# A change to a kernel

A Trainium2 kernel in Tile. Each change is traced through the code before it is run; then its result is given, and at the end why.

## The inputs

From the reference program:

~~~python
D_MODEL = 2048
BATCH = 1
SEQ = 256
DEPTH = 1
CHUNK = 64
H_A = 8
DK_A = 128
DV_A = 128
D_A = H_A * DK_A
H_B = 8
DH_B = 128
D_B = H_B * DH_B
N_PAST_CHUNKS = 8
BAND = N_PAST_CHUNKS + 1
REL_FUTURE = CHUNK - 1
REL_PAST = 2 * CHUNK - 1
N_REL = REL_FUTURE + REL_PAST + 1
D_FF = -(-8 * D_MODEL // (3 * 256)) * 256
N_IN = 4 * D_A + 3 * D_B + 2 * D_MODEL
EPS = 1e-6
kernel_name = "hybrid_hgrn2_chunkattn_gated_block"
_drawn_inputs = setup_inputs
def setup_inputs(seed: int = 0) -> dict:
    key = jax.random.key(seed)
    ks = jax.random.split(key, 16)
    f32 = jnp.float32
    def nrm(k, shape, scale):
        return jax.random.normal(k, shape, f32) * scale
    return {
        "x": nrm(ks[0], (BATCH, SEQ, D_MODEL), 1.0),
        "w_in": nrm(ks[1], (DEPTH, D_MODEL, N_IN), D_MODEL ** -0.5),
        "b_gate": nrm(ks[2], (DEPTH, 2 * D_MODEL), 0.02),
        "norm_mix": 1.0 + nrm(ks[3], (DEPTH, D_MODEL), 0.02),
        "norm_ffn": 1.0 + nrm(ks[4], (DEPTH, D_MODEL), 0.02),
        "hgrn_lb_logits": nrm(ks[5], (DEPTH + 1, D_A), 0.5),
        "hgrn_out_gain": 1.0 + nrm(ks[6], (DEPTH, D_A), 0.02),
        "q_gain": 1.0 + nrm(ks[7], (DEPTH, DH_B), 0.02),
        "k_gain": 1.0 + nrm(ks[8], (DEPTH, DH_B), 0.02),
        "rel_bias": nrm(ks[9], (DEPTH, H_B, N_REL), 0.1),
        "w_proj_a": nrm(ks[10], (DEPTH, D_A, D_MODEL), D_A ** -0.5),
        "w_proj_b": nrm(ks[11], (DEPTH, D_B, D_MODEL), D_B ** -0.5),
        "w_out": nrm(ks[12], (DEPTH, D_MODEL, D_MODEL), D_MODEL ** -0.5),
        "w_ffn_in": nrm(ks[13], (DEPTH, D_MODEL, 2 * D_FF), D_MODEL ** -0.5),
        "w_ffn_out": nrm(ks[14], (DEPTH, D_FF, D_MODEL), D_FF ** -0.5),
    }
def setup_inputs(seed=0):
    import zlib
    import numpy as np
    out = dict(_drawn_inputs(seed))
    spreads = {}
    factors = {'b_gate': 8.0,
     'norm_mix': 5.508,
     'norm_ffn': 16.623,
     'hgrn_lb_logits': 2.881,
     'hgrn_out_gain': 7.943,
     'q_gain': 8.0,
     'k_gain': 8.0,
     'rel_bias': 24.472}
    for name, (base, spread) in spreads.items():
        noise = np.random.default_rng([zlib.crc32(name.encode()), seed]).standard_normal(out[name].shape)
        drawn = base * np.exp(spread * noise) if base else spread * noise
        out[name] = __import__('jax').numpy.asarray(drawn.astype(out[name].dtype))
    for name, factor in factors.items():
        out[name] = (out[name] * factor).astype(out[name].dtype)
    return out
~~~

## The kernel

This version passes the check below.

~~~python
from contextlib import ExitStack
import numpy as np
import concourse.bass as bass
import concourse.tile as tile
from concourse import mybir
from concourse.masks import make_identity
from concourse._compat import with_exitstack
F32 = mybir.dt.float32
F32R = mybir.dt.float32r
U32 = mybir.dt.uint32
AF = mybir.ActivationFunctionType
ALU = mybir.AluOpType
AX = mybir.AxisListType
P = 128
T = 256
D = 2048
KD = D // P
DFF = 5632
NJ = DFF // 512
EPS = 1e-6
LEVELS = (64, 32, 16, 8, 4, 2, 1)
NEG = -1e30
LN_MIN = 2.0 ** -64
C_NM, C_NF, C_LB, C_OG, C_QG, C_KG = 0, 16, 32, 48, 56, 57
NPAR = 58
PREP_AHEAD = 500
N_WARM = 5
@with_exitstack
def block_kernel(ctx: ExitStack, tc: tile.TileContext, x, x_t, w_in, w_pa, w_pb, w_out, w_fi, w_fo,
                 params, b_gate, bias, masks, out):
    nc = tc.nc
    cpool = ctx.enter_context(tc.tile_pool(name="cpool", bufs=1))
    wraw_p = ctx.enter_context(tc.tile_pool(name="wraw", bufs=5))
    whi_p = ctx.enter_context(tc.tile_pool(name="whi", bufs=4))
    wlo_p = ctx.enter_context(tc.tile_pool(name="wlo", bufs=4))
    big = ctx.enter_context(tc.tile_pool(name="big", bufs=33))
    small = ctx.enter_context(tc.tile_pool(name="small", bufs=4))
    t2_p = ctx.enter_context(tc.tile_pool(name="t2", bufs=5))
    mm = ctx.enter_context(tc.tile_pool(name="mm", bufs=4, space=bass.MemoryType.PSUM))
    aux = ctx.enter_context(tc.tile_pool(name="aux", bufs=4, space=bass.MemoryType.PSUM))
    uid = [0]
    def nm(s):
        uid[0] += 1
        return f"{s}_{uid[0]}"
    def t4(shape, s, dt=F32):
        return big.tile(shape, dt, tag="t4", name=nm(s))
    def t_small(shape, s):
        return small.tile(shape, F32, tag=s, name=nm(s))
    def t2(shape, s):
        return t2_p.tile(shape, F32, tag="t2", name=nm(s))
    def bank(shape):
        return aux.tile(shape, F32, tag="bank", name=nm("bank"))
    ident = cpool.tile([P, P], F32, tag="ident", name="ident")
    make_identity(nc, ident)
    neg_half = cpool.tile([P, 8], F32, tag="neg_half", name="neg_half")
    nc.gpsimd.memset(neg_half, -0.5)
    nc.scalar.preload_act_table(AF.Exp)
    warm = cpool.tile([P, 512], F32, tag="warm", name="warm")
    nc.vector.memset(warm, 0.0)
    warm_ps = aux.tile([P, 512], F32, tag="bank", name="warm_ps")
    for _ in range(N_WARM):
        nc.tensor.matmul(warm_ps[:, 0:256], lhsT=warm[:, 0:P], rhs=warm[:, 0:256], start=True,
                         stop=True)
    def rsqrt_mean(dst, ss, n):
        w = ss.shape[-1]
        ms = t_small([P, 8], "ms")
        nc.vector.tensor_scalar(ms[:, :w], ss, 1.0 / n, EPS, ALU.mult, ALU.add)
        nc.gpsimd.tensor_tensor(out=dst, in0=ms[:, :w], in1=neg_half[:, :w], op=ALU.pow)
    running = []
    def tick():
        for g in list(running):
            if next(g, None) is None:
                running.remove(g)
    def start(g):
        running.append(g)
    def drain():
        while running:
            tick()
    first_block = [0]
    def fetch(w, nb, kc, n=4, pinned=False):
        raw = wraw_p.tile([P, 4, 512], F32, tag="raw", name=nm("raw"))
        for k in range(0, 4, n):
            sl = slice(k, k + n)
            d = nc.sync.dma_start(out=raw[:, sl, :], in_=w[nb, kc, :, sl, :])
            if pinned:
                tc.keep_in_program_order(d)
        return raw
    def load_weights(w, nb, kc, n=2, raw=None):
        raw = fetch(w, nb, kc) if raw is None else raw
        res = []
        for hf in range(2):
            src = raw[:, 2 * hf:2 * hf + 2, :]
            hi = whi_p.tile([P, 2, 512], F32R, tag="hi", name=nm("whi"))
            lo = wlo_p.tile([P, 2, 512], F32R, tag="lo", name=nm("wlo"))
            for k in range(0, 2, n):
                sl = slice(k, k + n)
                nc.scalar.copy(hi[:, sl, :], src[:, sl, :])
                nc.vector.tensor_tensor(out=lo[:, sl, :], in0=src[:, sl, :],
                                        in1=hi[:, sl, :].bitcast(F32), op=ALU.subtract)
            res += [(hi[:, 0, :], lo[:, 0, :]), (hi[:, 1, :], lo[:, 1, :])]
        return res
    def product(w, nb, n_chunks, act, prologue=None, last=False):
        ps = [mm.tile([P, 512], F32, tag="mm", name=nm("mm")) for _ in range(2)]
        for kc in range(n_chunks):
            if prologue is not None:
                ws = load_weights(w, nb, kc, 1 if kc < 2 else 2, prologue(kc))
            else:
                with tc.high_priority(offset=min(PREP_AHEAD, tc.cur_priority - first_block[0])):
                    ws = load_weights(w, nb, kc)
            order = [(k4, m) for k4 in range(4) for m in range(2)]
            if last and kc == n_chunks - 1:
                order = [(k4, m) for m in range(2) for k4 in range(4)]
            for n, (k4, m) in enumerate(order):
                wh, wl = ws[k4]
                ah, al = act(kc * 4 + k4, m)
                nc.tensor.matmul(ps[m], lhsT=ah, rhs=wh, start=kc == 0 and k4 == 0, stop=False)
                nc.tensor.matmul(ps[m], lhsT=ah, rhs=wl, start=False, stop=False)
                nc.tensor.matmul(ps[m], lhsT=al, rhs=wh, start=False,
                                 stop=kc == n_chunks - 1 and k4 == 3)
                if n % 4 == 3:
                    tick()
        return ps
    def split_tiles(s):
        return (t4([P, 4, T], s + "h", F32R), t4([P, 4, T], s + "l", F32R))
    def transpose_pair(nat, pair):
        pt = bank([P, 2, T])
        for j in range(2):
            c = (2 * pair + j) * P
            for m in range(2):
                nc.tensor.transpose(out=pt[:, j, m * P:(m + 1) * P], in_=nat[:, m, c:c + P],
                                    identity=ident)
        return pt
    def transpose_split_pair(nat, pair, hi, lo, gain=None):
        pt = transpose_pair(nat, pair)
        if gain is None:
            sl = slice(2 * pair, 2 * pair + 2)
            nc.scalar.copy(hi[:, sl, :], pt)
            nc.vector.tensor_tensor(out=lo[:, sl, :], in0=pt, in1=hi[:, sl, :].bitcast(F32),
                                    op=ALU.subtract)
            return
        for j in range(2):
            k = 2 * pair + j
            nc.scalar.activation(hi[:, k, :], pt[:, j, :], AF.Copy, scale=gain[:, k:k + 1])
            nc.vector.scalar_tensor_tensor(out=lo[:, k, :], in0=pt[:, j, :],
                                           scalar=gain[:, k:k + 1],
                                           in1=hi[:, k, :].bitcast(F32),
                                           op0=ALU.mult, op1=ALU.subtract)
    def transpose_split(nat, hi, lo, gain=None, wait=2):
        for _ in range(wait):
            yield 1
        for pair in range(2):
            transpose_split_pair(nat, pair, hi, lo, gain)
            yield 1
    def picker(tiles):
        def act(k, m):
            hi, lo = tiles[k // 4]
            return hi[:, k % 4, m * P:(m + 1) * P], lo[:, k % 4, m * P:(m + 1) * P]
        return act
    par = cpool.tile([P, NPAR], F32, tag="par", name="par")
    xs = []
    xT = []
    ss_x = cpool.tile([P, 2, 4], F32, tag="ss_x", name="ss_x")
    r1 = cpool.tile([P, 2], F32, tag="r1", name="r1")
    def sumsq_block(src, ss, c):
        for m in range(2):
            junk = t2([P, 512], "junk")
            nc.scalar.activation(junk, src[:, m, :], AF.Square, accum_out=ss[:, m, c:c + 1])
    def rstd_rows(ss, r):
        tot = t_small([P, 8], "tot")
        nc.vector.tensor_reduce(out=tot[:, 0:2], in_=ss, axis=AX.X, op=ALU.add)
        rsqrt_mean(r, tot[:, 0:2], D)
    x_v = x.rearrange("(m p) d -> p m d", p=P)
    def x_block(c):
        xt = t4([P, 4, T], "xt")
        with tc.high_priority():
            for i in range(0, 4, 2 if c == 0 else 4):
                sl = slice(i, i + (2 if c == 0 else 4))
                tc.keep_in_program_order(
                    nc.sync.dma_start(out=xt[:, sl, :], in_=x_t[c, :, sl, :]))
                if c == 0 and i == 0:
                    tc.keep_in_program_order(nc.sync.dma_start(out=par, in_=params))
            raw = fetch(w_in, 2, c, 1 if c < 2 else 2, pinned=True)
        hi, lo = split_tiles("xT")
        xT.append((hi, lo))
        for k in range(4):
            g = par[:, C_NM + 4 * c + k:C_NM + 4 * c + k + 1]
            nc.scalar.activation(hi[:, k, :], xt[:, k, :], AF.Copy, scale=g)
            nc.vector.scalar_tensor_tensor(out=lo[:, k, :], in0=xt[:, k, :], scalar=g,
                                           in1=hi[:, k, :].bitcast(F32), op0=ALU.mult,
                                           op1=ALU.subtract)
        if c == 3:
            with tc.high_priority():
                for i in range(4):
                    xn = t4([P, 2, 512], "x")
                    tc.keep_in_program_order(
                        nc.sync.dma_start(out=xn, in_=x_v[:, :, i * 512:(i + 1) * 512]))
                    xs.append(xn)
        return raw
    act_x = picker(xT)
    ps_f0 = product(w_in, 2, 4, act_x, prologue=x_block)
    first_block[0] = tc.cur_priority
    for c in range(4):
        sumsq_block(xs[c], ss_x, c)
    rstd_rows(ss_x, r1)
    msk = cpool.tile([P, len(LEVELS), 64], F32, tag="msk", name="msk")
    tc.keep_in_program_order(nc.sync.dma_start(out=msk, in_=masks))
    seg = t4([P, 4 * T], "seg")
    nc.gpsimd.memset(seg, 1.0)
    nc.gpsimd.memset(seg.rearrange("p (n l) -> p n l", l=64)[:, :, 0:1], 0.0)
    lbm = cpool.tile([P, 8], F32, tag="lbm", name="lbm")
    lbe = cpool.tile([P, 2, 8], F32, tag="lbe", name="lbe")
    one_m = cpool.tile([P, 8], F32, tag="one_m", name="one_m")
    lb_m1 = cpool.tile([P, 8], F32, tag="lb_m1", name="lb_m1")
    lb_c = cpool.tile([P, 8], F32, tag="lb_c", name="lb_c")
    l0, l1 = par[:, C_LB:C_LB + 8], par[:, C_LB + 8:C_LB + 16]
    nc.vector.tensor_tensor(out=lbm, in0=l0, in1=l1, op=ALU.max)
    nc.vector.tensor_tensor(out=lbe[:, 0, :], in0=l0, in1=lbm, op=ALU.subtract)
    nc.vector.tensor_tensor(out=lbe[:, 1, :], in0=l1, in1=lbm, op=ALU.subtract)
    nc.scalar.activation(lbe, lbe, AF.Exp)
    nc.vector.tensor_tensor(out=lbm, in0=lbe[:, 0, :], in1=lbe[:, 1, :], op=ALU.add)
    nc.vector.reciprocal(lbm, lbm)
    nc.vector.tensor_tensor(out=lb_c, in0=lbe[:, 0, :], in1=lbm, op=ALU.mult)
    nc.vector.tensor_scalar(lb_m1, lb_c, 1.0, -1.0, ALU.mult, ALU.add)
    nc.vector.tensor_scalar(one_m, lb_c, -1.0, 1.0, ALU.mult, ALU.add)
    nc.vector.tensor_scalar(lb_c, lb_c, LN_MIN, 0.0, ALU.max, ALU.add)
    qg = cpool.tile([P, 1], F32, tag="qg", name="qg")
    nc.vector.tensor_scalar(qg, par[:, C_QG:C_QG + 1], float(P) ** -0.5, 0.0, ALU.mult, ALU.add)
    kg = par[:, C_KG:C_KG + 1]
    def silu_nat(ps, s):
        nat = t4([P, 2, 512], s)
        for m in range(2):
            sg = t2([P, 512], "sig")
            nc.scalar.activation(sg, ps[m], AF.Sigmoid, scale=r1[:, m:m + 1])
            nc.vector.scalar_tensor_tensor(out=nat[:, m, :], in0=ps[m], scalar=r1[:, m:m + 1],
                                           in1=sg, op0=ALU.mult, op1=ALU.mult)
        return nat
    def scaled_nat(ps, s):
        nat = t4([P, 2, 512], s)
        for m in range(2):
            nc.scalar.activation(nat[:, m, :], ps[m], AF.Copy, scale=r1[:, m:m + 1])
        return nat
    def hgrn_forget(ps, half, b, kk):
        snat = t4([P, 2, 512], "snat")
        for m in range(2):
            nc.scalar.activation(snat[:, m, :], ps[m], AF.Sigmoid, scale=r1[:, m:m + 1])
        yield 1
        yield 1
        lf = t4([P, 4, T], "lf")
        for pair in range(2):
            pt = transpose_pair(snat, pair)
            for j in range(2):
                h = 2 * pair + j
                g = 4 * half + h
                nc.scalar.activation(lf[:, h, :], pt[:, j, :], AF.Ln, bias=lb_c[:, g:g + 1],
                                     scale=one_m[:, g:g + 1])
                nc.vector.tensor_scalar(kk[:, h, :], pt[:, j, :], lb_m1[:, g:g + 1],
                                        one_m[:, g:g + 1], ALU.mult, ALU.add)
            yield 1
        nc.vector.tensor_tensor_scan(out=b.rearrange("p h t -> p (h t)"), data0=seg,
                                     data1=lf.rearrange("p h t -> p (h t)"), initial=0.0,
                                     op0=ALU.mult, op1=ALU.add)
    def hgrn_query(ps, qT):
        qn = silu_nat(ps, "qn")
        yield 1
        yield 1
        for pair in range(2):
            pt = transpose_pair(qn, pair)
            nc.vector.tensor_copy(qT[:, 2 * pair:2 * pair + 2, :], pt)
            yield 1
    def level_factors(L, b, kk, qT):
        n = 512 // L
        def halves(ap):
            return ap.rearrange("p h t -> p (h t)").rearrange("p (n two l) -> p n two l",
                                                              two=2, l=L)
        e = t4([P, 4, T], "lev")
        ev, bv, kv, qv = halves(e), halves(b), halves(kk), halves(qT)
        ref = bv[:, :, 0, L - 1:L].to_broadcast([P, n, L])
        nc.vector.tensor_tensor(out=ev[:, :, 0, :], in0=ref, in1=bv[:, :, 0, :], op=ALU.subtract)
        far = None
        if L == 64:
            nc.gpsimd.tensor_copy(ev[:, :, 1, :], bv[:, :, 1, :])
            far = t4([P, 4, T], "far")
            e1 = b[:, :, 127:128].to_broadcast([P, 4, 64])
            e2 = b[:, :, 191:192].to_broadcast([P, 4, 64])
            nc.vector.tensor_tensor(out=far[:, :, 0:64], in0=e[:, :, 0:64], in1=e1, op=ALU.add)
            nc.vector.tensor_tensor(out=far[:, :, 64:128], in0=e1, in1=b[:, :, 64:128],
                                    op=ALU.subtract)
            nc.gpsimd.tensor_copy(far[:, :, 128:192], b[:, :, 128:192])
            nc.vector.tensor_tensor(out=far[:, :, 192:256], in0=b[:, :, 192:256], in1=e2,
                                    op=ALU.add)
            nc.scalar.activation(far, far, AF.Exp)
            nc.vector.tensor_tensor(out=far[:, :, 0:P], in0=far[:, :, 0:P], in1=kk[:, :, 0:P],
                                    op=ALU.mult)
            nc.vector.tensor_tensor(out=far[:, :, P:T], in0=far[:, :, P:T], in1=qT[:, :, P:T],
                                    op=ALU.mult)
        else:
            nc.vector.tensor_tensor(out=ev[:, :, 1, :], in0=bv[:, :, 1, :], in1=ref,
                                    op=ALU.subtract)
        nc.scalar.activation(e, e, AF.Exp)
        nc.vector.tensor_tensor(out=ev[:, :, 0, :], in0=ev[:, :, 0, :], in1=kv[:, :, 0, :],
                                op=ALU.mult)
        nc.vector.tensor_tensor(out=ev[:, :, 1, :], in0=ev[:, :, 1, :], in1=qv[:, :, 1, :],
                                op=ALU.mult)
        return e, far
    def level_scores(li, L, e, acc):
        pl = bank([P, 8, 64])
        for h in range(4):
            for i in range(2):
                xi = e[:, h, i * P:(i + 1) * P]
                nc.tensor.matmul(pl[:, 2 * h + i, :].rearrange("p (n l) -> p n l", l=L), lhsT=xi,
                                 rhs=xi.rearrange("p (n two l) -> p n two l", two=2,
                                                  l=L)[:, :, 1, :],
                                 start=True, stop=True)
        nc.vector.copy_predicated(
            out=acc.rearrange("p g (n two l) -> p g n two l", two=2, l=L)[:, :, :, 1, :],
            mask=msk[:, li, :].bitcast(U32).rearrange("p (n l) -> p n l", l=L)[
                :, None, :, :].to_broadcast([P, 8, 64 // L, L]),
            data=pl.rearrange("p g (n l) -> p g n l", l=L))
    def hgrn_mix(half, b, kk, qT, v, sg, hi, lo):
        gain = par[:, C_OG + 4 * half:C_OG + 4 * half + 4]
        acc = t4([P, 8, P], "acc")
        e, far = level_factors(LEVELS[0], b, kk, qT)
        for pair in range(2):
            pd = bank([P, 4, P])
            for j in range(4):
                h, i = 2 * pair + j // 2, j % 2
                nc.tensor.matmul(pd[:, j, :], lhsT=kk[:, h, i * P:(i + 1) * P],
                                 rhs=qT[:, h, i * P:(i + 1) * P], start=True, stop=True)
            nc.vector.tensor_tensor(out=acc[:, 4 * pair:4 * pair + 4, :], in0=pd,
                                    in1=ident[:, None, :].to_broadcast([P, 4, P]), op=ALU.mult)
            yield 1
        yield 1
        for li, L in enumerate(LEVELS):
            if li + 1 < len(LEVELS):
                nxt, _ = level_factors(LEVELS[li + 1], b, kk, qT)
            level_scores(li, L, e, acc)
            e = nxt
            yield 1
            yield 1
        sc = t2([P, 4, P], "sc")
        pf = bank([P, 4, P])
        for h in range(4):
            nc.tensor.matmul(pf[:, h, :], lhsT=far[:, h, 0:P], rhs=far[:, h, P:T], start=True,
                             stop=True)
        nc.scalar.copy(sc, pf)
        yield 1
        y = t4([P, 2, 512], "y")
        for i in range(2):
            po = bank([P, 4, P])
            for h in range(4):
                c = slice(h * P, (h + 1) * P)
                if i == 1:
                    nc.tensor.matmul(po[:, h, :], lhsT=sc[:, h, :], rhs=v[:, 0, c], start=True,
                                     stop=False)
                nc.tensor.matmul(po[:, h, :], lhsT=acc[:, 2 * h + i, :], rhs=v[:, i, c],
                                 start=i == 0, stop=True)
            ss = t_small([P, 8], "ss")
            junk = t2([P, 512], "junk")
            for h in range(4):
                nc.scalar.activation(junk[:, h * P:(h + 1) * P], po[:, h, :], AF.Square,
                                     accum_out=ss[:, h:h + 1])
            rs = t_small([P, 8], "rs")
            rsqrt_mean(rs[:, 0:4], ss[:, 0:4], P)
            for h in range(4):
                c = slice(h * P, (h + 1) * P)
                nc.vector.scalar_tensor_tensor(out=y[:, i, c], in0=po[:, h, :],
                                               scalar=rs[:, h:h + 1], in1=sg[:, i, c],
                                               op0=ALU.mult, op1=ALU.mult)
            yield 1
        yield from transpose_split(y, hi, lo, gain, wait=2)
    def head_norm_T(ps, gain, dst, s):
        nat = scaled_nat(ps, s)
        ss = t_small([P, 8], "ss")
        for m in range(2):
            junk = t2([P, 512], "junk")
            for h in range(4):
                c = slice(h * P, (h + 1) * P)
                nc.scalar.activation(junk[:, c], nat[:, m, c], AF.Square,
                                     accum_out=ss[:, 4 * m + h:4 * m + h + 1])
        rs = t_small([P, 8], "rs")
        rsqrt_mean(rs, ss, P)
        for m in range(2):
            v = nat[:, m, :].rearrange("p (h d) -> p h d", d=P)
            nc.vector.tensor_tensor(out=v, in0=v,
                                    in1=rs[:, 4 * m:4 * m + 4, None].to_broadcast([P, 4, P]),
                                    op=ALU.mult)
        for _ in range(4):
            yield 1
        for pair in range(2):
            pt = transpose_pair(nat, pair)
            nc.scalar.activation(dst[:, 2 * pair:2 * pair + 2, :], pt, AF.Copy, scale=gain)
            yield 1
    def attention(half, pair, qT, kT, v, yh, yl):
        g = 4 * half + 2 * pair
        bt = t4([P, 2, 3 * P], "bias")
        nc.sync.dma_start(out=bt, in_=bias[g // 2])
        nc.gpsimd.memset(bt.rearrange("p h (b s) -> p h b s", b=3)[0:64, :, 1:3, 64:P], NEG)
        s = t4([P, 2, 3 * P], "s")
        for j in range(2):
            h = 2 * pair + j
            pq = bank([P, 3 * P])
            nc.tensor.matmul(pq[:, 0:T], lhsT=qT[:, h, P:T], rhs=kT[:, h, :], start=True,
                             stop=True)
            nc.tensor.matmul(pq[:, T:T + P], lhsT=qT[:, h, 0:P], rhs=kT[:, h, 0:P],
                             start=True, stop=True)
            nc.vector.tensor_tensor(out=s[:, j, :], in0=pq, in1=bt[:, j, :], op=ALU.add)
        mx = t_small([P, 8], "mx")
        sm = t_small([P, 8], "sm")
        rc = t_small([P, 8], "rc")
        nc.vector.tensor_reduce(out=mx[:, 0:2], in_=s[:, :, 0:T], axis=AX.X, op=ALU.max,
                                negate=True)
        nc.vector.tensor_reduce(out=mx[:, 2:4], in_=s[:, :, T:3 * P], axis=AX.X, op=ALU.max,
                                negate=True)
        parts = [(c, j, slice(0, T) if c < 2 else slice(T, 3 * P))
                 for c, j in ((0, 0), (1, 1), (2, 0), (3, 1))]
        for c, j, sl in parts:
            nc.scalar.activation(s[:, j, sl], s[:, j, sl], AF.Exp, bias=mx[:, c:c + 1],
                                 accum_out=sm[:, c:c + 1])
        nc.vector.reciprocal(rc[:, 0:4], sm[:, 0:4])
        for c, j, sl in parts:
            nc.vector.tensor_scalar(s[:, j, sl], s[:, j, sl], rc[:, c:c + 1], 0.0, ALU.mult,
                                    ALU.add)
        for _ in range(4):
            yield 1
        pT = t4([P, 2, 3 * P], "pT")
        for j in range(2):
            pt = bank([P, 3 * P])
            for bi in range(3):
                c = slice(bi * P, (bi + 1) * P)
                nc.tensor.transpose(out=pt[:, c], in_=s[:, j, c], identity=ident)
            nc.scalar.copy(pT[:, j, :], pt)
        yield 1
        yield 1
        po = bank([P, 2, T])
        for j in range(2):
            h = 2 * pair + j
            cv = slice(h * P, (h + 1) * P)
            nc.tensor.matmul(po[:, j, 0:P], lhsT=v[:, 0, cv], rhs=pT[:, j, T:3 * P],
                             start=True, stop=True)
            nc.tensor.matmul(po[:, j, P:T], lhsT=v[:, 0, cv], rhs=pT[:, j, 0:P], start=True,
                             stop=False)
            nc.tensor.matmul(po[:, j, P:T], lhsT=v[:, 1, cv], rhs=pT[:, j, P:T], start=False,
                             stop=True)
        sl = slice(2 * pair, 2 * pair + 2)
        nc.scalar.copy(yh[:, sl, :], po)
        nc.vector.tensor_tensor(out=yl[:, sl, :], in0=po, in1=yh[:, sl, :].bitcast(F32),
                                op=ALU.subtract)
    def after(n, g):
        for _ in range(n):
            yield 1
        yield from g
    def begin(g):
        next(g)
        start(g)
    yaT, ybT = [], []
    for half in range(2):
        ps = ps_f0 if half == 0 else product(w_in, 2 + half, 4, act_x)
        b, kk, qT = (t4([P, 4, T], s) for s in ("b", "kk", "qT"))
        begin(hgrn_forget(ps, half, b, kk))
        begin(hgrn_query(product(w_in, 0 + half, 4, act_x), qT))
        v = scaled_nat(product(w_in, 4 + half, 4, act_x), "v")
        sg = silu_nat(product(w_in, 6 + half, 4, act_x), "sg")
        yaT.append(split_tiles("ya"))
        start(hgrn_mix(half, b, kk, qT, v, sg, *yaT[half]))
    for half in range(2):
        qT, kT = (t4([P, 4, T], s) for s in ("qbT", "kbT"))
        begin(head_norm_T(product(w_in, 8 + half, 4, act_x), qg, qT, "qb"))
        begin(head_norm_T(product(w_in, 10 + half, 4, act_x), kg, kT, "kb"))
        v = scaled_nat(product(w_in, 12 + half, 4, act_x), "vb")
        ybT.append(split_tiles("yb"))
        start(after(1, attention(half, 0, qT, kT, v, *ybT[half])))
        start(after(4, attention(half, 1, qT, kT, v, *ybT[half])))
    gates = {}
    for nb in range(4):
        for br in range(2):
            c = 4 * br + nb
            bg = t2([P, 512], "bg")
            nc.sync.dma_start(out=bg, in_=b_gate[c:c + 1, :].to_broadcast([P, 512]))
            ps = product(w_in, 14 + c, 4, act_x)
            gt = t4([P, 2, 512], "gate")
            for m in range(2):
                nc.vector.scalar_tensor_tensor(out=gt[:, m, :], in0=ps[m], scalar=r1[:, m:m + 1],
                                               in1=bg, op0=ALU.mult, op1=ALU.add)
                nc.scalar.activation(gt[:, m, :], gt[:, m, :], AF.Sigmoid)
            gates[br, nb] = gt
    act_a, act_b = picker(yaT), picker(ybT)
    mT = []
    for nb in range(4):
        ga, gb = gates[0, nb], gates[1, nb]
        ps = product(w_pa, nb, 2, act_a)
        for m in range(2):
            nc.vector.tensor_tensor(out=ga[:, m, :], in0=ps[m], in1=ga[:, m, :], op=ALU.mult)
        ps = product(w_pb, nb, 2, act_b)
        for m in range(2):
            nc.vector.tensor_tensor(out=gb[:, m, :], in0=ps[m], in1=gb[:, m, :], op=ALU.mult)
            nc.gpsimd.tensor_tensor(out=gb[:, m, :], in0=ga[:, m, :], in1=gb[:, m, :], op=ALU.add)
        mT.append(split_tiles("mT"))
        start(transpose_split(gb, *mT[nb]))
    act_m = picker(mT)
    x2T = []
    ss2 = cpool.tile([P, 2, 4], F32, tag="ss2", name="ss2")
    r2 = cpool.tile([P, 2], F32, tag="r2", name="r2")
    for nb in range(4):
        ps = product(w_out, nb, 4, act_m)
        for m in range(2):
            nc.vector.tensor_tensor(out=xs[nb][:, m, :], in0=ps[m], in1=xs[nb][:, m, :],
                                    op=ALU.add)
        x2T.append(split_tiles("x2T"))
        start(transpose_split(xs[nb], *x2T[nb], gain=par[:, C_NF + 4 * nb:C_NF + 4 * nb + 4]))
        sumsq_block(xs[nb], ss2, nb)
    rstd_rows(ss2, r2)
    act_x2 = picker(x2T)
    hT = []
    for j in range(NJ):
        ps = product(w_fi, j, 4, act_x2)
        hn = t4([P, 2, 512], "hn")
        for m in range(2):
            nc.scalar.activation(hn[:, m, :], ps[m], AF.Silu, scale=r2[:, m:m + 1])
        ps = product(w_fi, NJ + j, 4, act_x2)
        for m in range(2):
            nc.vector.scalar_tensor_tensor(out=hn[:, m, :], in0=ps[m], scalar=r2[:, m:m + 1],
                                           in1=hn[:, m, :], op0=ALU.mult, op1=ALU.mult)
        hT.append(split_tiles("hT"))
        start(transpose_split(hn, *hT[j]))
    act_h = picker(hT)
    out_v = out.rearrange("(m p) d -> p m d", p=P)
    for nb in range(4):
        ps = product(w_fo, nb, NJ, act_h, last=nb == 3)
        for m in range(2):
            pieces = 2 if nb == 3 and m == 1 else 1
            w = 512 // pieces
            for i in range(pieces):
                sl = slice(i * w, (i + 1) * w)
                nc.vector.tensor_tensor(out=xs[nb][:, m, sl], in0=ps[m][:, sl],
                                        in1=xs[nb][:, m, sl], op=ALU.add)
                nc.sync.dma_start(out=out_v[:, m, nb * 512 + i * w:nb * 512 + (i + 1) * w],
                                  in_=xs[nb][:, m, sl])
def _blocks(w):
    k, n = w.shape
    return np.ascontiguousarray(
        w.reshape(k // 512, 4, P, n // 512, 512).transpose(3, 0, 2, 1, 4))
def _level_masks():
    m = np.zeros((P, len(LEVELS), 64), np.float32)
    s = np.arange(P)[:, None]
    j = np.arange(64)[None, :]
    for i, L in enumerate(LEVELS):
        m[:, i, :] = (s // (2 * L) == j // L) & (s % (2 * L) < L)
    return m
def kernel(**inputs):
    import concourse.bacc as bacc
    from concourse.bass_utils import run_bass_kernel_spmd
    a = {k: np.asarray(v) for k, v in inputs.items()}
    cols = lambda v: v.reshape(-1, P).T
    params = np.concatenate(
        [cols(a["norm_mix"][0]), cols(a["norm_ffn"][0]), cols(a["hgrn_lb_logits"][0]),
         cols(a["hgrn_lb_logits"][1]), cols(a["hgrn_out_gain"][0]), cols(a["q_gain"][0]),
         cols(a["k_gain"][0])], axis=1)
    tq, ts = np.arange(P)[:, None], np.arange(P)[None, :]
    own = np.clip(tq - ts, -63, 127) + 63
    before = np.clip(tq - ts + P, -63, 127) + 63
    idx = np.concatenate([before, own, own], axis=1)
    bias = a["rel_bias"][0][:, idx].reshape(4, 2, P, 3 * P).transpose(0, 2, 1, 3)
    arrays = {
        "x": a["x"][0],
        "x_t": a["x"][0].T.reshape(4, 4, P, T).transpose(0, 2, 1, 3),
        "w_in": _blocks(a["w_in"][0]), "w_pa": _blocks(a["w_proj_a"][0]),
        "w_pb": _blocks(a["w_proj_b"][0]), "w_out": _blocks(a["w_out"][0]),
        "w_fi": _blocks(a["w_ffn_in"][0]), "w_fo": _blocks(a["w_ffn_out"][0]),
        "params": params, "b_gate": a["b_gate"][0].reshape(8, 512), "bias": bias,
        "masks": _level_masks(),
    }
    arrays = {f"in_{k}": np.ascontiguousarray(v) for k, v in arrays.items()}
    nc = bacc.Bacc("TRN2", target_bir_lowering=False, num_devices=1,
                   dynamic_dma_scratch_size=1024)
    args = []
    for k, v in arrays.items():
        ap = nc.dram_tensor(k, v.shape, mybir.dt.from_np(v.dtype), kind="ExternalInput").ap()
        if k.startswith("in_w_"):
            ap = ap.rearrange("n c p k f -> n c p k f")
        args.append(ap)
    args.append(nc.dram_tensor("out", (T, D), F32, kind="ExternalOutput").ap())
    with tile.TileContext(nc, schedule_with_timeline_sim=True) as tc:
        block_kernel(tc, *args)
    r = run_bass_kernel_spmd(nc, [arrays], core_ids=[0])
    return r.results[0]["out"].reshape(1, T, D)
~~~

## The check

Each version is built for the chip and then run in the instruction-level simulator with its race detector on. The run must end, and the outputs must be finite and agree with the reference within bounds. A version can fail by a data race, a semaphore race, a deadlock, NaN or inf, wrong values, a read of memory that it has not written, or a refusal by the build. The simulator fills memory that was never written with NaN and refuses most reads of bytes that still belong to an earlier tile. Tile gives a tile its slot at its first write; tiles of one tag take their slots in the order in which the code first writes them, while other ready work may be reordered; a deadlock over slots is found when the kernel is built.

## Change 1, to the kernel above

~~~diff
--- before.py
+++ after.py
@@ -18,7 +18,7 @@
 DFF = 5632
 NJ = DFF // 512
 EPS = 1e-6
-LEVELS = (64, 32, 16, 8, 4, 2, 1)
+LEVELS = (32, 8, 2)
 NEG = -1e30
 LN_MIN = 2.0 ** -64
 C_NM, C_NF, C_LB, C_OG, C_QG, C_KG = 0, 16, 32, 48, 56, 57
@@ -30,12 +30,13 @@
                  params, b_gate, bias, masks, out):
     nc = tc.nc
     cpool = ctx.enter_context(tc.tile_pool(name="cpool", bufs=1))
-    wraw_p = ctx.enter_context(tc.tile_pool(name="wraw", bufs=5))
+    wraw_p = ctx.enter_context(tc.tile_pool(name="wraw", bufs=4))
     whi_p = ctx.enter_context(tc.tile_pool(name="whi", bufs=4))
     wlo_p = ctx.enter_context(tc.tile_pool(name="wlo", bufs=4))
     big = ctx.enter_context(tc.tile_pool(name="big", bufs=33))
     small = ctx.enter_context(tc.tile_pool(name="small", bufs=4))
-    t2_p = ctx.enter_context(tc.tile_pool(name="t2", bufs=5))
+    t6_p = ctx.enter_context(tc.tile_pool(name="t6", bufs=2))
+    t2_p = ctx.enter_context(tc.tile_pool(name="t2", bufs=3))
     mm = ctx.enter_context(tc.tile_pool(name="mm", bufs=4, space=bass.MemoryType.PSUM))
     aux = ctx.enter_context(tc.tile_pool(name="aux", bufs=4, space=bass.MemoryType.PSUM))
     uid = [0]
@@ -48,6 +49,8 @@
         return small.tile(shape, F32, tag=s, name=nm(s))
     def t2(shape, s):
         return t2_p.tile(shape, F32, tag="t2", name=nm(s))
+    def t6(s):
+        return t6_p.tile([P, 8, 192], F32, tag="t6", name=nm(s))
     def bank(shape):
         return aux.tile(shape, F32, tag="bank", name=nm("bank"))
     ident = cpool.tile([P, P], F32, tag="ident", name="ident")
@@ -202,7 +205,7 @@
     for c in range(4):
         sumsq_block(xs[c], ss_x, c)
     rstd_rows(ss_x, r1)
-    msk = cpool.tile([P, len(LEVELS), 64], F32, tag="msk", name="msk")
+    msk = cpool.tile([P, len(LEVELS) + 1, 192], F32, tag="msk", name="msk")
     tc.keep_in_program_order(nc.sync.dma_start(out=msk, in_=masks))
     seg = t4([P, 4 * T], "seg")
     nc.gpsimd.memset(seg, 1.0)
@@ -267,74 +270,117 @@
             pt = transpose_pair(qn, pair)
             nc.vector.tensor_copy(qT[:, 2 * pair:2 * pair + 2, :], pt)
             yield 1
+    def far_factors(b, kk, qT):
+        far = t4([P, 4, T], "far")
+        e0, e1, e2 = (b[:, :, c:c + 1].to_broadcast([P, 4, 64]) for c in (63, 127, 191))
+        nc.vector.tensor_tensor(out=far[:, :, 0:64], in0=e0, in1=b[:, :, 0:64], op=ALU.subtract)
+        nc.vector.tensor_tensor(out=far[:, :, 0:64], in0=far[:, :, 0:64], in1=e1, op=ALU.add)
+        nc.vector.tensor_tensor(out=far[:, :, 64:128], in0=e1, in1=b[:, :, 64:128],
+                                op=ALU.subtract)
+        nc.gpsimd.tensor_copy(far[:, :, 128:192], b[:, :, 128:192])
+        nc.vector.tensor_tensor(out=far[:, :, 192:256], in0=b[:, :, 192:256], in1=e2, op=ALU.add)
+        nc.scalar.activation(far, far, AF.Exp)
+        nc.vector.tensor_tensor(out=far[:, :, 0:P], in0=far[:, :, 0:P], in1=kk[:, :, 0:P],
+                                op=ALU.mult)
+        nc.vector.tensor_tensor(out=far[:, :, P:T], in0=far[:, :, P:T], in1=qT[:, :, P:T],
+                                op=ALU.mult)
+        return far
+    def flat(ap):
+        return ap.rearrange("p h t -> p (h t)")
+    def parts(L):
+        n = 32 // L
+        off = 0
+        for i in range(3):
+            yield i, slice(off, off + n * (3 - i) * L)
+            off += n * (3 - i) * L
     def level_factors(L, b, kk, qT):
-        n = 512 // L
-        def halves(ap):
-            return ap.rearrange("p h t -> p (h t)").rearrange("p (n two l) -> p n two l",
-                                                              two=2, l=L)
-        e = t4([P, 4, T], "lev")
-        ev, bv, kv, qv = halves(e), halves(b), halves(kk), halves(qT)
-        ref = bv[:, :, 0, L - 1:L].to_broadcast([P, n, L])
-        nc.vector.tensor_tensor(out=ev[:, :, 0, :], in0=ref, in1=bv[:, :, 0, :], op=ALU.subtract)
-        far = None
-        if L == 64:
-            nc.gpsimd.tensor_copy(ev[:, :, 1, :], bv[:, :, 1, :])
-            far = t4([P, 4, T], "far")
-            e1 = b[:, :, 127:128].to_broadcast([P, 4, 64])
-            e2 = b[:, :, 191:192].to_broadcast([P, 4, 64])
-            nc.vector.tensor_tensor(out=far[:, :, 0:64], in0=e[:, :, 0:64], in1=e1, op=ALU.add)
-            nc.vector.tensor_tensor(out=far[:, :, 64:128], in0=e1, in1=b[:, :, 64:128],
+        n = 32 // L
+        ek = t4([P, 4, T], "ek")
+        eq = t6("eq")
+        kv, bk = (flat(z).rearrange("p (n l) -> p n l", l=L) for z in (ek, b))
+        nc.vector.tensor_tensor(out=kv, in0=bk[:, :, L - 1:L].to_broadcast([P, 1024 // L, L]),
+                                in1=bk, op=ALU.subtract)
+        bq, qq = (flat(z).rearrange("p (g n l) -> p g n l", g=8, l=4 * L) for z in (b, qT))
+        segs = []
+        for i, c in parts(L):
+            w = (3 - i) * L
+            ev = eq[:, :, c].rearrange("p g (n l) -> p g n l", l=w)
+            segs.append((ev, qq[:, :, :, (i + 1) * L:]))
+            if L == 32 and i == 1:
+                nc.gpsimd.tensor_copy(ev, bq[:, :, :, 2 * L:])
+                continue
+            ref = bq[:, :, :, (i + 1) * L - 1:(i + 1) * L].to_broadcast([P, 8, n, w])
+            nc.vector.tensor_tensor(out=ev, in0=bq[:, :, :, (i + 1) * L:], in1=ref,
                                     op=ALU.subtract)
-            nc.gpsimd.tensor_copy(far[:, :, 128:192], b[:, :, 128:192])
-            nc.vector.tensor_tensor(out=far[:, :, 192:256], in0=b[:, :, 192:256], in1=e2,
-                                    op=ALU.add)
-            nc.scalar.activation(far, far, AF.Exp)
-            nc.vector.tensor_tensor(out=far[:, :, 0:P], in0=far[:, :, 0:P], in1=kk[:, :, 0:P],
-                                    op=ALU.mult)
-            nc.vector.tensor_tensor(out=far[:, :, P:T], in0=far[:, :, P:T], in1=qT[:, :, P:T],
-                                    op=ALU.mult)
-        else:
-            nc.vector.tensor_tensor(out=ev[:, :, 1, :], in0=bv[:, :, 1, :], in1=ref,
-                                    op=ALU.subtract)
-        nc.scalar.activation(e, e, AF.Exp)
-        nc.vector.tensor_tensor(out=ev[:, :, 0, :], in0=ev[:, :, 0, :], in1=kv[:, :, 0, :],
-                                op=ALU.mult)
-        nc.vector.tensor_tensor(out=ev[:, :, 1, :], in0=ev[:, :, 1, :], in1=qv[:, :, 1, :],
-                                op=ALU.mult)
-        return e, far
-    def level_scores(li, L, e, acc):
-        pl = bank([P, 8, 64])
-        for h in range(4):
-            for i in range(2):
-                xi = e[:, h, i * P:(i + 1) * P]
-                nc.tensor.matmul(pl[:, 2 * h + i, :].rearrange("p (n l) -> p n l", l=L), lhsT=xi,
-                                 rhs=xi.rearrange("p (n two l) -> p n two l", two=2,
-                                                  l=L)[:, :, 1, :],
-                                 start=True, stop=True)
-        nc.vector.copy_predicated(
-            out=acc.rearrange("p g (n two l) -> p g n two l", two=2, l=L)[:, :, :, 1, :],
-            mask=msk[:, li, :].bitcast(U32).rearrange("p (n l) -> p n l", l=L)[
-                :, None, :, :].to_broadcast([P, 8, 64 // L, L]),
-            data=pl.rearrange("p g (n l) -> p g n l", l=L))
+            if L == 32 and i == 0:
+                ref = bq[:, :, 0, 63:64].to_broadcast([P, 8, 64])
+                nc.vector.tensor_tensor(out=eq[:, :, 32:96], in0=eq[:, :, 32:96], in1=ref,
+                                        op=ALU.add)
+        nc.scalar.activation(ek, ek, AF.Exp)
+        nc.scalar.activation(eq, eq, AF.Exp)
+        nc.vector.tensor_tensor(out=ek, in0=ek, in1=kk, op=ALU.mult)
+        for ev, qv in segs:
+            nc.vector.tensor_tensor(out=ev, in0=ev, in1=qv, op=ALU.mult)
+        return ek, eq
+    def level_scores(li, L, ek, eq, acc):
+        n = 32 // L
+        for pair in range(4):
+            pl = bank([P, 2, 192])
+            for j in range(2):
+                g = 2 * pair + j
+                nc.tensor.matmul(pl[:, j, :], lhsT=ek[:, g // 2, (g % 2) * P:(g % 2 + 1) * P],
+                                 rhs=eq[:, g, :], start=True, stop=True)
+            av = acc[:, 2 * pair:2 * pair + 2, :].rearrange("p g (n l) -> p g n l", l=4 * L)
+            for i, c in parts(L):
+                w = (3 - i) * L
+                nc.vector.copy_predicated(
+                    out=av[:, :, :, (i + 1) * L:],
+                    mask=msk[:, li, c].bitcast(U32).rearrange("p (n l) -> p n l", l=w)[
+                        :, None, :, :].to_broadcast([P, 2, n, w]),
+                    data=pl[:, :, c].rearrange("p g (n l) -> p g n l", l=w))
+            if pair % 2 == 1:
+                yield 1
+    def next_factors(b, qT):
+        eq = t6("eq1")
+        nc.gpsimd.tensor_copy(eq[:, :, 0:P], flat(qT).rearrange("p (g t) -> p g t", t=P))
+        bo, qo = (flat(z).rearrange("p (g n two) -> p g n two", g=8, two=2) for z in (b, qT))
+        up = eq[:, :, P:192]
+        nc.vector.tensor_tensor(out=up, in0=bo[:, :, :, 1], in1=bo[:, :, :, 0], op=ALU.subtract)
+        nc.scalar.activation(up, up, AF.Exp)
+        nc.vector.tensor_tensor(out=up, in0=up, in1=qo[:, :, :, 1], op=ALU.mult)
+        return eq
+    def next_scores(kk, eq, acc):
+        for pair in range(4):
+            pl = bank([P, 2, 192])
+            for j in range(2):
+                g = 2 * pair + j
+                nc.tensor.matmul(pl[:, j, :], lhsT=kk[:, g // 2, (g % 2) * P:(g % 2 + 1) * P],
+                                 rhs=eq[:, g, :], start=True, stop=True)
+            sl = slice(2 * pair, 2 * pair + 2)
+            nc.vector.tensor_tensor(out=acc[:, sl, :], in0=pl[:, :, 0:P],
+                                    in1=ident[:, None, :].to_broadcast([P, 2, P]), op=ALU.mult)
+            nc.vector.copy_predicated(
+                out=acc[:, sl, :].rearrange("p g (n two) -> p g n two", two=2)[:, :, :, 1],
+                mask=msk[:, len(LEVELS), 0:64].bitcast(U32)[:, None, :].to_broadcast([P, 2, 64]),
+                data=pl[:, :, P:192])
+            if pair % 2 == 1:
+                yield 1
     def hgrn_mix(half, b, kk, qT, v, sg, hi, lo):
         gain = par[:, C_OG + 4 * half:C_OG + 4 * half + 4]
         acc = t4([P, 8, P], "acc")
-        e, far = level_factors(LEVELS[0], b, kk, qT)
-        for pair in range(2):
-            pd = bank([P, 4, P])
-            for j in range(4):
-                h, i = 2 * pair + j // 2, j % 2
-                nc.tensor.matmul(pd[:, j, :], lhsT=kk[:, h, i * P:(i + 1) * P],
-                                 rhs=qT[:, h, i * P:(i + 1) * P], start=True, stop=True)
-            nc.vector.tensor_tensor(out=acc[:, 4 * pair:4 * pair + 4, :], in0=pd,
-                                    in1=ident[:, None, :].to_broadcast([P, 4, P]), op=ALU.mult)
-            yield 1
+        eq = next_factors(b, qT)
+        yield 1
+        yield 1
+        nxt = level_factors(LEVELS[0], b, kk, qT)
+        yield from next_scores(kk, eq, acc)
         yield 1
         for li, L in enumerate(LEVELS):
+            ek, eq = nxt
             if li + 1 < len(LEVELS):
-                nxt, _ = level_factors(LEVELS[li + 1], b, kk, qT)
-            level_scores(li, L, e, acc)
-            e = nxt
+                nxt = level_factors(LEVELS[li + 1], b, kk, qT)
+            else:
+                far = far_factors(b, kk, qT)
+            yield from level_scores(li, L, ek, eq, acc)
             yield 1
             yield 1
         sc = t2([P, 4, P], "sc")
@@ -540,11 +586,16 @@
     return np.ascontiguousarray(
         w.reshape(k // 512, 4, P, n // 512, 512).transpose(3, 0, 2, 1, 4))
 def _level_masks():
-    m = np.zeros((P, len(LEVELS), 64), np.float32)
+    m = np.zeros((P, len(LEVELS) + 1, 192), np.float32)
     s = np.arange(P)[:, None]
-    j = np.arange(64)[None, :]
-    for i, L in enumerate(LEVELS):
-        m[:, i, :] = (s // (2 * L) == j // L) & (s % (2 * L) < L)
+    for li, L in enumerate(LEVELS):
+        off = 0
+        for i in range(3):
+            w = (3 - i) * L
+            j = np.arange(32 // L * w)[None, :]
+            m[:, li, off:off + j.size] = (s // (4 * L) == j // w) & (s // L % 4 == i)
+            off += j.size
+    m[:, -1, 0:64] = s == 2 * np.arange(64)[None, :]
     return m
 def kernel(**inputs):
     import concourse.bacc as bacc
~~~

### Trace

**1. Hunks in order.**
- `LEVELS` goes from seven entries to `(32, 8, 2)`.
- `wraw` goes from 5 to 4 bufs and `t2` from 5 to 3. A new pool `t6` has 2 bufs of [P, 8, 192].
- `msk` becomes [P, 4, 192].
- `far_factors` is split out. `flat` and `parts` are new. `level_factors` now returns `ek` (t4) and `eq` (t6).
- `level_scores` becomes a generator over four [P, 2, 192] banks.
- `next_factors` and `next_scores` handle the diagonal and the distance-one pairs.
- `hgrn_mix` is reordered, and `_level_masks` is rewritten on the host.

**2. SBUF bytes per partition.** Does it still fit?
- Old pools: wraw 5·8192 = 40960, whi + wlo 32768, big 33·4096 = 135168, t2 5·2048 = 10240. Sum 219136.
- New pools: 32768 + 32768 + 135168 + t6 2·6144 = 12288 + t2 3·2048 = 6144. Sum 219136, unchanged.
- `small` has seven tags (tot, ms, ss, rs, mx, sm, rc) ·4·32 = 896.
- cpool, rounded to 32: ident 512, neg_half 32, warm 2048, par 256, ss_x 32, r1 32, msk 3072, lbm 32, lbe 64, one_m, lb_m1, lb_c, qg, ss2, r2 at 32 each. Sum 6272.
- Total 226304. The Trainium skill (SBUF — State Buffer) gives 224 KiB = 229376 active, less the descriptor scratch, which the kernel sets by `dynamic_dma_scratch_size=1024`. That leaves 228352, so 2048 bytes stay free. Small constants of the builder are not printed but should fit.

**3. `parts` offsets.** For each L, n = 32/L and the lengths are n·(3-i)·L = 96, 64, 32. The slices are 0:96, 96:160 and 160:192. With w = (3-i)L, `eq[:, :, c]` splits into n = 96/(3L) = 32/L groups: 1, 4, 16. `bq` with l = 4L gives 128/(4L) = 1, 4, 16 groups, the same counts. For L=2, i=2, w=2: ev is [P,8,16,2] and `bq[:, :, :, 6:]` is [P,8,16,2]. Each operand has three free dims at most, which the three 3-D patterns of tensor_tensor hold.

**4. Exponents at L=32.** `seg` is zero at each multiple of 64, so b restarts at 64. Does every product span that restart correctly?
- ek: b[end of 32-block] - b[s], never across a restart, ≤ 0.
- i=0: keys 0..31, queries 32..127 in columns 0..95. Tokens 64..127 sit in columns 32..95. The code forms b[t]-b[31], then `eq[:, :, 32:96]` adds `bq[:, :, 0, 63:64]`, giving b[63]-b[31]+b[t]. Correct and ≤ 0, and the positive intermediate is never exponentiated.
- i=1: keys 32..63 have reference 63. Queries 64..127 need b[t] alone, which the gpsimd copy supplies; `continue` skips the subtract.
- i=2: reference 95, queries 96..127, in one chunk.
All exponents are nonpositive, so neither masked nor used products can be inf.

**5. L=8 and L=2.** Groups are 32 and 8 tokens, inside one 64-chunk. L=8, group 1 (tokens 32..63), i=1: keys 40..47, reference 47, queries 48..63, w=16. ek's block end is 47. They match. L=2, last group 120..127, i=2: keys 124,125, reference 125, queries 126,127. Good.

**6. Coverage of pairs.** 128→blocks of 32 by the first level, 32→8 by the second, 8→2 by the third. Pairs inside a block of two are (even s, s+1) plus the diagonal. `next_factors` makes q[t]·exp(b[t]-b[t-1]) for odd t, and `next_scores` multiplies by kk. The mask `s == 2 * arange(64)` picks s = t-1. No pair is left out or taken twice.

**7. Masks.** Level column j has group j//w, and the key test is `s // (4L) == j // w` and `s // L % 4 == i`. Device view: column j = n·w + l maps to acc column n·4L+(i+1)L+l. For s=41, L=8: s//32=1, s//8%4=1, so i=1 with j in 16..31 maps to t = 32+16+0..15 = 48..63. Agrees. The three predicated copies overlap in columns but select disjoint partitions. The data array is [128,4,192], as is the tile; float 1.0 viewed as U32 is nonzero.

**8. acc.** Is it read before it is written? `tensor_tensor(out=acc[:, sl, :], ...)` for four pairs writes all eight [P] groups (zeros off the diagonal) before the distance-one copy and before any level, as `yield from next_scores` precedes the loop. Group index g = 2h+i matches `ek[:, g // 2, (g % 2) * P:...]` and the flattened eq; the later use `acc[:, 2 * h + i, :]` agrees.

**9. eq bytes.** In `next_factors`, 0:128 comes from the gpsimd copy and 128:192 from the subtract. In `level_factors` the three slices cover 192 before Exp. ek is written whole through `kv`. Nothing unwritten reaches a matmul. GpSimd only touches SBUF here.

**10. PSUM.** [P, 2, 192] is 1536 bytes, one 2 KiB bank. Each matmul is start and stop. The second start clears bits of the first, but the Trainium skill (PSUM — Partial Sum Buffer) says bits go, not data, and nothing accumulates there. Each copy_predicated takes one PSUM input. Tile orders the same-bank accesses of the PE and DVE.

**11. far.** far[0:64] = b63 - b[s] + b127, as before through e. `far` is assigned in the `else` at L=2, before `pf` reads it. In hgrn_mix `nxt` is unpacked at the loop top before being replaced, so factors match levels. The local list `parts` in `attention` shadows only there.

**12. Ticks.** Yields of the mix: 2 + 2 + 1 + 3·4 + 1 + 2 + 4 = 24; before, 2+1+14+1+2+4 = 24. b, kk and qT are complete before `start(hgrn_mix)`: the query generator has 16 ticks. The second mix starts 32 ticks after the first, so the two do not overlap.

**13. Slots: can a cycle form?**
- t6: eq1 and eq32 are live together. eq8 takes eq1's slot after `next_scores`, traced earlier. eq2 takes eq32's, whose scores are also earlier. Two suffice.
- t2: sc and two junks make three; sc is freed by the i=1 matmuls. sc appears on tick 18 of a mix, inside a product with no inline t2 tile, and the second mix ends before any `bg`. With sc and junk0 held, junk1 has the third slot.
- t4: previously acc, far, e, nxt; now acc plus two eks, or one ek and far. Pressure falls, and b/kk/qT are last read after 13 yields, as before.
- wraw: the prologue pins four fetches, exactly four slots. The fifth waits for raw 0, whose release needs only scalar and vector splits, with no dependence on msk or xs.

**14. Weighing.** No fault was found. The riskiest access is the span of tokens 64..127 at L=32, closed by the added `bq[:, :, 0, 63:64]`. Next come the three t2 slots, closed by the tick count. What remains open is the space margin of about 2 KiB and the builder's own acceptance of access patterns. The forecast is a pass.

Verdict before the run: it passes the check (chance of passing: 88 in 100).

### Result

The version passed the check.

## Why change 1 passed

A near version deadlocked:

~~~text
DeadlockException: Deadlock detected!
Tile hn_1419_8299 (needed by I-8300, InstActivation from kernel.py::564) is waiting for a slot of tag 't4' of pool 'big' (bufs=30); all of that tag's slots are held by hTh_1001_5769, hTh_1050_6066, hTh_1099_6363, hTh_1148_6660, hTh_1197_6957, hTh_1246_7254, hTh_1295_7551, hTh_1344_7848, hTh_1393_8145, hTl_1002_5770, hTl_1051_6067, hTl_1100_6364, hTl_1149_6661, hTl_1198_6958, hTl_1247_7255, hTl_1296_7552, hTl_1345_7849, hTl_1394_8146, x2Th_864_4967, x2Th_892_5131, x2Th_920_5295, x2Th_948_5459, x2Tl_865_4968, x2Tl_893_5132, x2Tl_921_5296, x2Tl_949_5460, x_31_276, x_32_278, x_33_280, x_34_282.
[cut]
~~~

From that version to this one:

~~~diff
--- before.py
+++ after.py
@@ -31,11 +31,11 @@
     nc = tc.nc
     cpool = ctx.enter_context(tc.tile_pool(name="cpool", bufs=1))
-    wraw_p = ctx.enter_context(tc.tile_pool(name="wraw", bufs=5))
+    wraw_p = ctx.enter_context(tc.tile_pool(name="wraw", bufs=4))
     whi_p = ctx.enter_context(tc.tile_pool(name="whi", bufs=4))
     wlo_p = ctx.enter_context(tc.tile_pool(name="wlo", bufs=4))
-    big = ctx.enter_context(tc.tile_pool(name="big", bufs=30))
+    big = ctx.enter_context(tc.tile_pool(name="big", bufs=33))
     small = ctx.enter_context(tc.tile_pool(name="small", bufs=4))
     t6_p = ctx.enter_context(tc.tile_pool(name="t6", bufs=2))
-    t2_p = ctx.enter_context(tc.tile_pool(name="t2", bufs=5))
+    t2_p = ctx.enter_context(tc.tile_pool(name="t2", bufs=3))
     mm = ctx.enter_context(tc.tile_pool(name="mm", bufs=4, space=bass.MemoryType.PSUM))
     aux = ctx.enter_context(tc.tile_pool(name="aux", bufs=4, space=bass.MemoryType.PSUM))
~~~

The change adds two `t6` buffers of 6144 bytes each. It pays for them with one `wraw` buffer (8192) and two `t2` buffers (4096), and leaves `big` at `bufs=33`. The near version has the same 219136-byte sum over these pools, but with `big` at 30, `wraw` at 5 and `t2` at 5.

Its message lists 30 holders of `t4`: 4 `x`, 8 `x2T`, 9 `hTh` and 9 `hTl`. `hn` of the tenth pass over `NJ` is the 31st. None of the holders can go before it. `hT` is read by `product(w_fo, ...)`, `x2T` by the `product(w_fi, ...)` calls up to the eleventh pass, and `xs` by the last add.

With `bufs=33`, the eleventh pass needs 4 + 8 + 20 + 1 = 33, exactly full. The last two `hT` tiles are written only after the final `w_fi` product, when `x2T` is free. Earlier in that pass, while the tenth `hn` is transposed under the first product, 4 + 8 + 18 + `hn` + 2 is at most 33.

The smaller pools hold as well: a mix needs `sc` and two `junk`, which is three `t2`, and `eq` never needs more than two `t6`. The rule, that a first write waits for a slot of its tag, comes from the message and the check's text.

On a chip. No chip run of this version is shown, and a pass in the simulator leaves that open.

The trace in hindsight. The forecast was right. Step 13 decided it for `t6`, `t2` and `wraw`, and step 4 for the values. Recounted: 226304 bytes in all, 24 yields, `sc` on tick 18, last read of `b` after 13 yields.

Step 13 judged `t4` only by the mix ("Pressure falls"). It never counted the peak in the FFN loop, where all 33 slots are used; that is the count on which the near version fails.

Step 2 rested on a guess about unprinted builder constants ("should fit"). The pass settles that doubt and the builder's acceptance of the access patterns.

To carry over. When a new pool is paid for out of other pools' `bufs`, count each shrunk tag at its own peak over the whole kernel, long-lived tiles included. Here `t4` peaks in the FFN loop, far from the edited mix.
